# A change to a kernel

A Trainium2 kernel in raw Bass. Each change is traced through the code before it is run; then its result is given, and at the end why.

## The inputs

From the reference program:

~~~python
D_MODEL = 1024
BATCH = 1
SEQ = 1024
DEPTH = 2
DEC_BATCH = 8
DEC_SEQ = 4
PAST_LEN = 256
PAGE_SIZE = 128
N_A_LAYERS = DEPTH // 2
N_B_LAYERS = DEPTH - N_A_LAYERS
SGU_CHUNK = 128
SGU_GROUPS = 8
SGU_GROUP_DIM = D_MODEL // SGU_GROUPS
N_HEADS = 16
HEAD_DIM = D_MODEL // N_HEADS
SB_BLOCK = 128
SB_BIAS_INIT = -8.0
D_FF = ((8 * D_MODEL // 3 + 255) // 256) * 256
NORM_EPS = 1e-6
kernel_name = 'yoco_sgu_stickbreaking_decode_step'
_drawn_inputs = setup_inputs
def setup_inputs(seed: int = 0) -> dict:
    key = jax.random.key(seed)
    ks = jax.random.split(key, 24)
    n_pages = PAST_LEN // PAGE_SIZE
    n_used = DEC_BATCH * n_pages
    n_phys = (n_used * 5) // 4
    def w(k, shape, fan_in):
        return jax.random.normal(k, shape, jnp.float32) * (fan_in ** -0.5)
    def gain(k, shape):
        return 1.0 + 0.02 * jax.random.normal(k, shape, jnp.float32)
    perm = jax.random.permutation(ks[4], n_phys)[:n_used]
    page_table = perm.reshape(DEC_BATCH, n_pages).astype(jnp.int32)
    return {
        'x_prompt': jax.random.normal(ks[0], (BATCH, SEQ, D_MODEL), jnp.float32),
        'x_sample': jax.random.normal(ks[1], (DEC_BATCH, DEC_SEQ, D_MODEL), jnp.float32),
        'cache_k': jax.random.normal(ks[2], (n_phys, PAGE_SIZE, N_HEADS, HEAD_DIM), jnp.float32),
        'cache_v': jax.random.normal(ks[3], (n_phys, PAGE_SIZE, N_HEADS, HEAD_DIM), jnp.float32),
        'page_table': page_table,
        'norm_mix_g': gain(ks[5], (DEPTH, D_MODEL)),
        'a_w_in': w(ks[6], (N_A_LAYERS, D_MODEL, 2 * D_MODEL), D_MODEL),
        'a_v_g': gain(ks[7], (N_A_LAYERS, D_MODEL)),
        'a_ws': w(ks[8], (N_A_LAYERS, SGU_GROUPS, SGU_CHUNK, SGU_CHUNK), SGU_CHUNK),
        'a_bs': 1.0 + 0.02 * jax.random.normal(ks[9], (N_A_LAYERS, SGU_GROUPS, SGU_CHUNK), jnp.float32),
        'a_w_out': w(ks[10], (N_A_LAYERS, D_MODEL, D_MODEL), D_MODEL),
        'kv_norm_g': gain(ks[11], (D_MODEL,)),
        'w_k': w(ks[12], (D_MODEL, D_MODEL), D_MODEL),
        'w_v': w(ks[13], (D_MODEL, D_MODEL), D_MODEL),
        'b_w_q': w(ks[14], (N_B_LAYERS, D_MODEL, D_MODEL), D_MODEL),
        'b_sb_bias': SB_BIAS_INIT + 0.1 * jax.random.normal(ks[21], (N_B_LAYERS, N_HEADS), jnp.float32),
        'b_w_o': w(ks[15], (N_B_LAYERS, D_MODEL, D_MODEL), D_MODEL),
        'norm_ffn_g': gain(ks[16], (DEPTH, D_MODEL)),
        'w_gate': w(ks[17], (DEPTH, D_MODEL, D_FF), D_MODEL),
        'w_up': w(ks[18], (DEPTH, D_MODEL, D_FF), D_MODEL),
        'w_down': w(ks[19], (DEPTH, D_FF, D_MODEL), D_FF),
        'norm_final_g': gain(ks[20], (D_MODEL,)),
    }
def setup_inputs(seed=0):
    import zlib
    import numpy as np
    out = dict(_drawn_inputs(seed))
    spreads = {}
    factors = {'cache_k': 6.479,
     'cache_v': 5.131,
     'a_v_g': 8.328,
     'a_bs': 4.701,
     'kv_norm_g': 7.724,
     'b_w_q': 4.004,
     'b_sb_bias': 8.0,
     'norm_ffn_g': 3.193,
     'norm_final_g': 8.565}
    for name, (base, spread) in spreads.items():
        noise = np.random.default_rng([zlib.crc32(name.encode()), seed]).standard_normal(out[name].shape)
        drawn = base * np.exp(spread * noise) if base else spread * noise
        out[name] = __import__('jax').numpy.asarray(drawn.astype(out[name].dtype))
    for name, factor in factors.items():
        out[name] = (out[name] * factor).astype(out[name].dtype)
    return out
~~~

## The kernel

This version passes the check below. Parts that the changes do not touch are left out, as marked.

~~~python
from contextlib import ExitStack
import concourse.bass as bass
from concourse import mybir
P = 128
F32 = mybir.dt.float32
F32R = mybir.dt.float32r
I32 = mybir.dt.int32
ALU = mybir.AluOpType
ACT = mybir.ActivationFunctionType
D = 1024
KT = D // P
SEQ = 1024
DB, DL = 8, 4
RS = DB * DL
R = SEQ + RS
RT = SEQ // P
NC = 3
CH = R // NC
# ... lines 19 to 21 left out
FT = DFF // P
FG = FT // 2
# ... lines 24 to 26 left out
TB = 512
# ... lines 28 to 30 left out
Q_FFN = [24, 24 + 6 * FG + 24 + 8]
# ... lines 32 to 40 left out
T_END = T_FFN[1] + 12 * FG
X_LOAD = 0
X_NORM = [3 + 2 * RT + 1]
X_NORM.append(X_NORM[0] + NC)
X_VT = X_NORM[1] + NC
X_NORM.append(X_VT + 3 * KT)
X_NORM.append(X_NORM[2] + NC)
# ... lines 48 to 55 stand in the diff
    s = 11 + 2 * g if g < 6 else 16 + g
    return u, s
def freed_by():
    f = {}
# ... lines 60 to 66 left out
    for q0, t0 in zip(Q_FFN, T_FFN):
# ... lines 68 to 81 left out
LATER = [u for u, (b, j, e, c0) in enumerate(UNITS) if j > 0]
# ... lines 83 to 85 left out
K_ROWS_AT = [10, 11, 12]
V_ROWS_AT = [20, 21, 22]
S_START = 7
S_SCORES = [8, 9, 10, 11]
# ... lines 90 to 95 stand in the diff
        return (p, c, s - lag) if s - lag < NU else None
    return (p - 1, 1 - c, s - lag + NU) if not isinstance(p, int) or p > 0 else None
def yoco_step(nc, x_prompt, x_sample, cache_k, cache_v, page_table, norm_mix_g, a_w_in, a_v_g, a_ws, a_bs, a_w_out,
              kv_norm_g, w_k, w_v, b_w_q, b_sb_bias, b_w_o, norm_ffn_g, w_gate, w_up, w_down, norm_final_g,
              y_prompt, y_sample, k_prompt, v_prompt, k_sample, v_sample, sgu_v):
    ds = bass.ds
    n_phys = cache_k.shape[0]
    with ExitStack() as ctx:
        def sb(name, shape, dt=F32, where=ctx):
            return where.enter_context(nc.sbuf_tensor(name, shape, dt))
# ... lines 106 to 113 stand in the diff
        w_hi = sb("w_hi", [P, 2, D], F32R)
        w_lo = sb("w_lo", [P, 2, D], F32R)
        ident = sb("ident", [P, P])
        ident_r = sb("ident_r", [P, P], F32R)
        neg_ones = sb("neg_ones", [P, P])
        neg_tri = sb("neg_tri", [P, P])
        mask_r = sb("mask_r", [P, P], F32R)
        gains = sb("gains", [P, 7 * KT])
        ones_col = sb("ones_col", [P, KT])
# ... lines 123 to 128 stand in the diff
            bs_b = sb("bs_b", [P, KT, P], where=sgu)
            with ExitStack() as load:
                x_in = sb("x_in", [P, RT, D], where=load)
                xs_in = sb("xs_in", [RS, D], where=load)
                ws_in = sb("ws_in", [P, KT, P], where=load)
                gain_rows = sb("gain_rows", [7 * KT, P], where=load)
                load_sq = sb("load_sq", [P, 2, R], where=load)
            v_all = sb("v_all", [P, KT, R], where=sgu)
            ev = sb("ev", [P, 2, R], where=sgu)
# ... lines 138 to 140 left out
        with ExitStack() as ffn:
# ... lines 142 to 145 left out
            gate = sb("gate", [P, 2, R], where=ffn)
            up = sb("up", [P, 2, R], where=ffn)
        o_all = h
        with ExitStack() as att:
# ... lines 150 to 157 left out
            k_page = sb("k_page", [P, DB * PAGES, P], where=att)
            k_page_t = sb("k_page_t", [P, 2, PG, P], where=att)
            v_page = sb("v_page", [P, DB * PAGES, P], where=att)
            q_blk = sb("q_blk", [P, DB, 2 * DL], where=att)
            s_fn = sb("s_fn", [P, 3, SC], where=att)
            s_sp = s_a = s_fn
            s_bias = sb("s_bias", [1, DB, 2, DL], where=att)
            s_mask = sb("s_mask", [RS, DB, 2, DL], where=att)
            page_ids = sb("page_ids", [1, DB * PAGES], I32, att)
# ... lines 167 to 175 stand in the diff
        gain_in = sem("gain_in")
        ws_in_s = sem("ws_in_s")
        x_in_s = [sem(f"x_in_s{i}") for i in range(RT + 1)]
# ... lines 179 to 183 left out
        tile_done = sem("tile_done")
        tile_out = sem("tile_out")
        aux_done = sem("aux_done")
        aux_out = sem("aux_out")
        sq_done = sem("sq_done")
        sq_added = sem("sq_added")
        r_done = sem("r_done")
# ... lines 191 to 223 left out
        kp_in = sem("kp_in")
# ... lines 225 to 230 left out
        s_c = sem("s_c")
        s_ad = sem("s_ad")
        s_pv = sem("s_pv")
# ... lines 234 to 240 stand in the diff
            return ap.rearrange("p (c j) -> p c j", c=NC)
        def slot(q):
            for q0 in Q_FFN:
                if q0 <= q < q0 + 6 * FG and (q - q0) % 4 >= 2:
                    return w_hi2[:, (q - q0) % 2], w_lo2[:, (q - q0) % 2]
# ... lines 246 to 254 left out
        ys2 = y_sample.rearrange("b l d -> (b l) d")
# ... lines 256 to 259 left out
        def _(sync):
# ... lines 261 to 270 left out
            sync.dma_start(xs_in[:], x_sample.rearrange("b l d -> (b l) d")).then_inc(x_in_s[RT], 16)
# ... lines 272 to 296 left out
            def ffn_loads(layer):
                q0, wg, wu, wd = Q_FFN[layer], w_gate[layer], w_up[layer], w_down[layer]
                for n in range(4):
                    load(q0 + n, col_slab(wu if n % 2 else wg, n // 2), n % 2)
                with sync.Fori(0, FG - 1) as g:
                    for n in range(4):
                        load(q0 + 4 + 6 * g + n, col_slab(wu if n % 2 else wg, 2 * g + 2 + n // 2), n % 2)
                    for n in range(2):
                        load(q0 + 8 + 6 * g + n, row_slab(wd, 2 * g + n), n)
                for n in range(2):
                    load(q0 + 6 * FG - 2 + n, row_slab(wd, FT - 2 + n), n)
            ffn_loads(0)
            kqv = (w_k, b_w_q[0], w_v)
            for n in range(3):
                load(Q_KQV + n, col_slab(kqv[n], 0), n % 2)
            for n in range(2):
                load(Q_KQV + 3 + n, col_slab(kqv[n], 1), (3 + n) % 2)
            sync.wait_ge(tile_done, T_KQV)
            sync.dma_start(page_ids[:], page_table.rearrange("(o b) n -> o (b n)", o=1)).then_inc(ids_in, 16)
            sync.wait_ge(ids_in, 16)
            def load_pages(cache, p, dst, landed, used=None, value=None):
                for n in range(DB * PAGES):
                    page = sync.value_load(page_ids[0:1, n:n + 1], min_val=0, max_val=n_phys - 1)
                    if n == 0 and used is not None:
# ... lines 321 to 323 left out
            def next_pages(p):
                load_pages(ck2, p + 1, k_page, kp_in, aux_done, X_ATT + 10 * p + 4)
# ... lines 326 to 340 left out
            load(Q_O - 1, col_slab(w_v, PAIRS - 1), (Q_O - 1) % 2)
            next_pages(PAIRS - 2)
            with sync.Fori(0, KT // 2) as i:
# ... lines 344 to 349 stand in the diff
            gp.memset(ident[:], 0.0)
            gp.memset(neg_ones[:], -1.0)
            gp.memset(neg_tri[:], -1.0)
            gp.memset(scratch[:, 0:P], 0.0)
            gp.memset(eps[:], EPS)
# ... lines 355 to 365 left out
            gp.tensor_copy(mask_r[:], scratch[:, 0:P]).then_inc(pool_const, 1)
            for n in range(2):
                pool.wait_ge(aux_out, X_LOAD + 2 + n)
# ... lines 369 to 371 left out
            def split(q, step, i, par, gain, scaled, ring=2, used=tile_done):
# ... lines 373 to 381 left out
                if gain is None:
                    one = ones_col[:].unsqueeze(2).to_broadcast([P, KT, P])
                    gp.tensor_tensor(hi, raw, one, ALU.mult).then_inc(w_hi_done, 1)
                else:
                    g8 = gains[:, KT * gain:KT * gain + KT].unsqueeze(2).to_broadcast([P, KT, P])
                    gp.tensor_tensor(hi, raw, g8, ALU.mult).then_inc(w_hi_done, 1)
                    gp.tensor_tensor(raw, raw, g8, ALU.mult).then_inc(w_scaled, 1)
# ... lines 389 to 392 left out
            pool.wait_ge(aux_out, X_LOAD + 1)
# ... lines 394 to 408 left out
            def ffn_splits(layer, gain, scaled):
                q0 = Q_FFN[layer]
# ... lines 411 to 424 left out
                for n in range(16 + 6 * (FG - 3), 6 * FG):
                    split(q0 + n, 0, 0, n % 2, None, 0, 4)
# ... lines 427 to 429 left out
                scaled += 1
                split(Q_KQV + n, 0, 0, n, (G_KV, G_MIX1)[n], scaled)
            for n in range(2, 5):
                scaled += 1
                split(Q_KQV + n, 0, 0, n % 2, (G_KV, G_MIX1, G_KV)[n % 3], scaled)
            pool.wait_ge(tile_done, T_KQV)
            gp.memset(s_mask[:], 0.0).then_inc(s_mask_done, 1)
            pool.wait_ge(s_mask_done, 1)
            gp.affine_select(out=s_mask[:], in_=s_mask[:], pattern=[[DL, DB], [0, 2], [1, DL]], compare_op=ALU.is_gt,
                             fill=MASKED, base=0, channel_multiplier=-1).then_inc(s_mask_done, 1)
            pool.wait_ge(s_mask_done, 2)
            gp.affine_select(out=s_mask[:], in_=s_mask[:], pattern=[[-DL, DB], [0, 2], [0, DL]], compare_op=ALU.is_ge,
# ... lines 442 to 462 left out
        def _(pe):
            mm = nc.tensor.matmul
            def bank_free(t):
                if not isinstance(t, int) or t >= 2:
                    pe.wait_ge(tile_out, t - 1)
            def project(t, par, q, slab, first_input=None):
# ... lines 469 to 472 left out
                for k in range(KT):
# ... lines 474 to 476 left out
                    for n, (w, x) in enumerate(((hi, in_hi), (hi, in_lo), (lo, in_hi))):
                        for c in range(NC):
                            last = mm(out[:, c, 0:CH], w[:, ks], x[:, k, c * CH:c * CH + CH],
                                      start=(k == 0 and n == 0), stop=(k == KT - 1 and n == 2))
                last.then_inc(tile_done, 1)
            def aux_free(x):
                if not isinstance(x, int) or x >= 2:
                    pe.wait_ge(aux_out, x - 1)
            def row_sums(event):
                pe.wait_ge(sq_added, KT * (event + 1))
                for c in range(NC):
                    x = X_NORM[event] + c
                    aux_free(x)
                    mm(aux[:, x % 2, 0:CH], neg_ones[:], scratch[:, c * CH:c * CH + CH],
                       start=True, stop=True).then_inc(aux_done, 1)
            def to_rows(src, x, par):
                for rnd in range(3):
                    aux_free(x + rnd)
                    bank = aux[:, (par + rnd) % 2, :]
                    if rnd < 2:
                        for c in range(4):
                            at = (4 * rnd + c) * P
                            last = nc.tensor.transpose(bank[:, c * P:c * P + P], src[:, at:at + P], ident[:])
                    else:
                        last = nc.tensor.transpose(bank[0:RS, 0:P], src[:, SEQ:R], ident[:])
                    last.then_inc(aux_done, 1)
# ... lines 503 to 506 left out
            for n in range(2):
                aux_free(1 + n)
                for c in range(4):
                    last = nc.tensor.transpose(aux[:, (1 + n) % 2, c * P:c * P + P], ws_in[:, 4 * n + c, :], ident[:])
                last.then_inc(aux_done, 1)
            for r in range(RT):
                pe.wait_ge(x_in_s[r], 16)
                for n in range(2):
                    x = 3 + 2 * r + n
                    aux_free(x)
                    for c in range(4):
                        at = (4 * n + c) * P
                        last = nc.tensor.transpose(aux[:, x % 2, c * P:c * P + P], x_in[:, r, at:at + P], ident[:])
                    last.then_inc(aux_done, 1)
            pe.wait_ge(x_in_s[RT], 16)
            x = 3 + 2 * RT
            aux_free(x)
            for k in range(KT):
                last = nc.tensor.transpose(aux[:, x % 2, k * RS:k * RS + RS], xs_in[:, k * P:k * P + P],
                                           ident[0:RS, 0:RS])
            last.then_inc(aux_done, 1)
# ... lines 528 to 539 left out
            def spatial(g, par, t, tpar):
                pe.wait_ge(aux_out, X_VT + 3 * g + 3)
# ... lines 542 to 547 left out
                mm(out[:, SEQ:R], v_row[0:RS, par, RT, :], w32.rearrange("p o t -> p (o t)"),
                   start=True, stop=True).then_inc(tile_done, 1)
# ... lines 550 to 560 left out
            def projections(t0, q0, first_input):
                project(t0, 0, q0, q0, first_input)
                project(t0 + 1, 1, q0 + 1, q0 + 1)
                with pe.Fori(1, KT // 2) as i:
# ... lines 565 to 573 stand in the diff
                        bank_free(t + n)
                        out = ps[:, 3 * (n % 2):3 * (n % 2) + 3, :]
                        ns = slice(n * P, n * P + P)
                        for f in range(2):
                            hi, lo = slot(slab + f)
                            for m, (w, x) in enumerate(((hi, hid_hi), (hi, hid_lo), (lo, hid_hi))):
                                for c in range(NC):
# ... lines 581 to 586 stand in the diff
                    project(t0 + n, n % 2, q0 + n, q0 + n)
                with pe.Fori(0, (FG - 1) // 2) as i:
                    for c in range(2):
                        for n in range(4):
# ... lines 591 to 597 stand in the diff
            zs = ps[:, 5, 0:3 * SC]
            os_ = ps[:, 5, 3 * SC:4 * SC]
            def scores(p, c, u):
                b, j, e, c0 = UNITS[u]
# ... lines 602 to 606 left out
                last = mm(z, k_t[rows, c, P * j:P * j + P], q_t[rows, c, TB * b + c0:TB * b + TB],
                          start=True, stop=not diag, skip_group_check=True)
                if diag:
                    last = mm(z[:, 0:P], ident_r[:], mask_r[:], start=False, stop=True, skip_group_check=True)
                last.then_inc(z_done, 1)
            def take_later(p, c, u):
                b, j, e, c0 = UNITS[u]
                bank = ps[:, u % 4, :]
# ... lines 615 to 622 left out
            def values(p, c, u):
# ... lines 624 to 626 left out
                if u == 0:
                    pe.wait_ge(aux_out, X_ATT + 10 * p)
# ... lines 629 to 633 left out
            def rows_round(src, x, rnd):
                pe.wait_ge(aux_out, x)
                if rnd < 2:
                    for i in range(4):
                        at = (4 * rnd + i) * P
                        last = nc.tensor.transpose(tr[:, i * P:i * P + P], src[:, at:at + P], ident[:])
                else:
                    last = nc.tensor.transpose(tr[0:RS, 0:P], src[:, SEQ:R], ident[:])
                last.then_inc(aux_done, 1)
            def sample_scores(p, c, rnd):
                pe.wait_ge(aux_out, X_ATT + 10 * p + rnd + 1)
                for i in range(PG):
                    b, j = divmod(PG * rnd + i, PAGES)
                    at = j * SC + b * 2 * DL
                    last = mm(zs[:, at:at + 2 * DL], k_page_t[:, rnd % 2, i, :], q_blk[:, b, :],
                              start=False, stop=False, skip_group_check=True)
                if rnd == 3:
                    last = mm(zs[0:RS, 2 * SC:3 * SC], k_t[:, c, SEQ:R], q_blk[:].rearrange("p b l -> p (b l)"),
                              start=False, stop=False, skip_group_check=True)
                last.then_inc(s_scored, 1)
            def extras(p, c, s, more):
                if more and s in PROJ_AT:
# ... lines 656 to 663 left out
                    for k in range(KT):
                        ks = slice(k * P, k * P + P)
                        for m, (w, x) in enumerate(((hi, in_hi), (hi, in_lo), (lo, in_hi))):
                            last = mm(pj, w[:, ks], x[:, k, chunk * CH:chunk * CH + CH],
                                      start=(k == 0 and m == 0), stop=(k == KT - 1 and m == 2))
                    last.then_inc(chunk_done, 1)
                if s in PAGE_AT:
# ... lines 671 to 674 left out
                    for i in range(PG):
                        last = nc.tensor.transpose(tr[:, i * P:i * P + P], k_page[:, PG * rnd + i, :], ident[:])
# ... lines 677 to 705 left out
                if s == S_VALUES:
# ... lines 707 to 709 left out
                    for n in range(DB * PAGES):
                        b, j = divmod(n, PAGES)
                        at = b * 2 * DL
                        last = mm(os_[:, at:at + 2 * DL], v_page[:, n, :], s_a[:, j, at:at + 2 * DL],
                                  start=False, stop=(n == DB * PAGES - 1), skip_group_check=True)
                    last.then_inc(s_pv, 1)
# ... lines 716 to 730 left out
            pe.wait_ge(tile_out, T_KQV + 3)
            for rnd in range(3):
                rows_round(k_t[:, 0, :], X_KV + rnd, rnd)
            for rnd in range(3):
                rows_round(scratch, X_KV + 3 + rnd, rnd)
# ... lines 736 to 738 left out
                for c in range(2):
                    pair(2 * i + c + 1, 1 - c)
            pair(PAIRS - 1, 1, more=False)
# ... lines 742 to 751 stand in the diff
            def squares(k, src, buf, src_sem, value):
                act.wait_ge(src_sem, value)
                if not isinstance(k, int) or k >= 2:
                    act.wait_ge(sq_added, k - 1)
                fn(buf, src, ACT.Square).then_inc(sq_done, 1)
            def rms(event):
                for c in range(NC):
                    x = X_NORM[event] + c
                    act.wait_ge(aux_done, x + 1)
                    fn(scratch[:, c * CH:c * CH + CH], aux[:, x % 2, 0:CH], ACT.Sqrt, bias=eps[:, 0:1],
                       scale=-1.0 / D).then_inc(aux_out, 1)
            def rows_out(x, par, dst):
                for rnd in range(3):
                    act.wait_ge(aux_done, x + rnd + 1)
                    bank = aux[:, (par + rnd) % 2, :]
                    if rnd < 2:
                        nc.scalar.copy(dst[:, 4 * rnd:4 * rnd + 4, :],
                                       bank.rearrange("p (c m) -> p c m", c=4)).then_inc(aux_out, 1)
                    else:
                        nc.scalar.copy(dst[0:RS, RT, :], bank[0:RS, 0:P]).then_inc(aux_out, 1)
            def high(k, src, slot_k):
                nc.scalar.copy(in_hi[:, slot_k, :], src).then_inc(hi_done, 1)
            act.wait_ge(aux_done, 1)
            nc.scalar.copy(gains[:], aux[:, 0, 0:7 * KT]).then_inc(aux_out, 1)
            for n in range(2):
                act.wait_ge(aux_done, 2 + n)
                nc.scalar.copy(ws_t[:, 4 * n:4 * n + 4, :],
                               aux[:, (1 + n) % 2, :].rearrange("p (c m) -> p c m", c=4)).then_inc(aux_out, 1)
            for r in range(RT):
                for n in range(2):
                    x = 3 + 2 * r + n
                    act.wait_ge(aux_done, x + 1)
                    nc.scalar.copy(h[:, 4 * n:4 * n + 4, r * P:r * P + P],
                                   aux[:, x % 2, :].rearrange("p (c m) -> p c m", c=4)).then_inc(aux_out, 1)
            x = 3 + 2 * RT
            act.wait_ge(aux_done, x + 1)
            nc.scalar.copy(h[:, :, SEQ:R], aux[:, x % 2, 0:KT * RS].rearrange("p (k m) -> p k m", k=KT))\
                .then_inc(aux_out, 1)
            act.wait_ge(aux_out, x + 1)
# ... lines 791 to 794 left out
            for n in range(KT):
                act.wait_ge(tile_out, n + 1)
                fn(v_all[:, n, :], ev[:, n % 2, :], ACT.Gelu).then_inc(v_act, 1)
                squares(KT + n, v_all[:, n, :], ev[:, n % 2, :], v_act, n + 1)
            def gelu_u(g, par, t):
                act.wait_ge(tile_out, t + 1)
                if not isinstance(g, int) or g >= 2:
                    act.wait_ge(y_ready, g - 1)
                fn(u_t[:, par, :], ev[:, par, :], ACT.Gelu).then_inc(u_act, 1)
# ... lines 804 to 806 left out
            def v_rows_out(g, par, turn, done_t):
                if done_t is not None:
                    act.wait_ge(tile_done, done_t)
                    act.wait_ge(sgu_out[par], 16 * turn)
                rows_out(X_VT + 3 * g, (X_VT + 3 * par) % 2, v_row[:, par])
                act.wait_ge(aux_out, X_VT + 3 * g + 3)
                act.dma_start(sgu2[:, ds(g * P, P)], v_row[0:RS, par, RT, :]).then_inc(sgu_out[par], 16)
# ... lines 814 to 824 left out
            for g in range(KT):
                act.wait_ge(y_ready, g + 1)
                if g == 0:
# ... lines 828 to 840 stand in the diff
                def hidden(t, f, buf, ff, free_t):
                    act.wait_ge(tile_out, t + 1)
                    fn(gate[:, ff, :], gate[:, ff, :], ACT.Silu).then_inc(silu_done, 1)
                    act.wait_ge(prod_done, FT * layer + f + 1)
                    if free_t is not None:
                        act.wait_ge(tile_done, free_t)
                    nc.scalar.copy(hid_hi[:, buf, ff, :], up[:, ff, :]).then_inc(hid_hi_done, 1)
                for ff in range(2):
                    hidden(t0 + 2 * ff, ff, 0, ff, None)
                for ff in range(2):
                    hidden(t0 + 4 + 2 * ff, 2 + ff, 1, ff, None)
                with act.Fori(0, (FG - 3) // 2) as i:
                    for c in range(2):
                        for ff in range(2):
                            hidden(t0 + 16 + 24 * i + 12 * c + 2 * ff, 4 + 4 * i + 2 * c + ff, c, ff,
                                   t0 + 16 + 24 * i + 12 * c)
# ... lines 857 to 863 stand in the diff
            rms(3)
            tr = aux[:, 1, :]
            zs = ps[:, 5, 0:3 * SC]
            def exp_part(p, c, u):
# ... lines 868 to 870 left out
                fn(z, z, ACT.Exp).then_inc(e_done, 1)
            def log_part(p, c, u):
# ... lines 873 to 875 left out
                fn(z, z, ACT.Ln, bias=1.0).then_inc(l_done, 1)
# ... lines 877 to 883 left out
            def rows_round_out(x, rnd, dst):
                act.wait_ge(aux_done, x + 1)
                if rnd < 2:
                    nc.scalar.copy(dst[:, 4 * rnd:4 * rnd + 4, :],
                                   tr.rearrange("p (c m) -> p c m", c=4)).then_inc(aux_out, 1)
                else:
                    nc.scalar.copy(dst[0:RS, RT, :], tr[0:RS, 0:P]).then_inc(aux_out, 1)
            def write_rows(p, x, src, to_prompt, to_sample, written):
                act.wait_ge(aux_out, x + 1)
                act.dma_start(rows_of(to_prompt[:, ds(p * P, P)]), src[:, 0:RT, :]).then_inc(written, 16)
                act.dma_start(to_sample[:, ds(p * P, P)], src[0:RS, RT, :]).then_inc(written, 16)
            def extras(p, c, s, more):
                if s in PAGE_AT:
# ... lines 897 to 901 left out
                    act.wait_ge(aux_done, X_ATT + 10 * p + rnd + 1)
                    nc.scalar.copy(k_page_t[:, rnd % 2], tr.rearrange("p (c m) -> p c m", c=4)).then_inc(aux_out, 1)
# ... lines 904 to 921 left out
                if s == S_LOG:
                    act.wait_ge(s_m, p + 1)
                    fn(s_fn[:], s_fn[:], ACT.Exp).then_inc(s_e, 1)
                    act.wait_ge(s_e, p + 1)
                    fn(s_fn[:], s_fn[:], ACT.Ln, bias=1.0).then_inc(s_l, 1)
                if s == S_LATER:
                    act.wait_ge(s_c, p + 1)
                    fn(s_a[:].rearrange("p j n -> p (j n)"), zs, ACT.Exp).then_inc(s_ad, 1)
# ... lines 930 to 953 left out
            act.wait_ge(s_out, PAIRS)
            for n in range(KT):
                act.wait_ge(kept, n + 1)
# ... lines 957 to 973 stand in the diff
            def low(k, src, slot_k):
                dve.wait_ge(hi_done, k + 1)
                vec.tensor_tensor(in_lo[:, slot_k, :], src, as32(in_hi[:, slot_k, :]), ALU.subtract)\
                    .then_inc(in_ready, 1)
            def add_squares(k, buf, first):
                dve.wait_ge(sq_done, k + 1)
                if first:
                    vec.tensor_copy(scratch[:], buf).then_inc(sq_added, 1)
                else:
                    dve.wait_ge(sq_added, k)
                    vec.tensor_tensor(scratch[:], scratch[:], buf, ALU.add).then_inc(sq_added, 1)
            def row_scale(event, dst):
                dve.wait_ge(aux_out, X_NORM[event] + NC)
                vec.reciprocal(dst[:], scratch[:]).then_inc(r_done, 1)
                dve.wait_ge(r_done, event + 1)
            def scaled_out(t, par, dst):
                dve.wait_ge(tile_done, t + 1)
                vec.tensor_tensor(chunks(dst), ps[:, 3 * par:3 * par + 3, 0:CH], chunks(r_row[:]), ALU.mult)\
                    .then_inc(tile_out, 1)
# ... lines 993 to 1006 left out
            for g in range(KT):
                vec.scalar_tensor_tensor(v_all[:, g, :], v_all[:, g, :], gains[:, KT * G_V + g:KT * G_V + g + 1],
                                         r_v[:], ALU.mult, ALU.mult).then_inc(v_normed, 1)
            scaled_out(9, 1, ev[:, 1, :])
            dve.wait_ge(const_in, 32)
            def gated(g, par, t, tpar):
                dve.wait_ge(tile_done, t + 1)
# ... lines 1014 to 1016 left out
                vec.tensor_tensor(vg[:, 0:SEQ].rearrange("p (c t) -> p c t", t=P),
                                  s[:, 0:SEQ].rearrange("p (c t) -> p c t", t=P),
                                  bg.to_broadcast([P, RT, P]), ALU.add).then_inc(s_added, 1)
                vec.tensor_tensor(vg[:, SEQ:R].rearrange("p (b t) -> p b t", t=DL),
                                  s[:, SEQ:R].rearrange("p (b t) -> p b t", t=DL),
                                  bg[:, :, 0:DL].to_broadcast([P, DB, DL]), ALU.add).then_inc(tile_out, 1)
                dve.wait_ge(tile_out, t + 1)
                dve.wait_ge(s_added, g + 1)
                dve.wait_ge(u_act, g + 1)
                vec.tensor_tensor(vg, vg, u_t[:, par, :], ALU.mult).then_inc(y_ready, 1)
            with dve.Fori(0, 3) as i:
                for c in range(2):
                    dve.wait_ge(u_act, 2 * i + c + 1)
                    scaled_out(10 + 4 * i + 2 * c, 0, ev[:, c, :])
                    gated(2 * i + c, c, 11 + 4 * i + 2 * c, 1)
            gated(6, 0, 22, 0)
# ... lines 1033 to 1047 stand in the diff
                row_scale(event, r_row)
                def hidden(t, f, buf, ff):
                    scaled_out(t, 0, gate[:, ff, :])
                    scaled_out(t + 1, 1, up[:, ff, :])
                    dve.wait_ge(tile_out, t + 2)
                    dve.wait_ge(silu_done, FT * layer + f + 1)
                    vec.tensor_tensor(up[:, ff, :], gate[:, ff, :], up[:, ff, :], ALU.mult).then_inc(prod_done, 1)
                    dve.wait_ge(hid_hi_done, FT * layer + f + 1)
                    vec.tensor_tensor(hid_lo[:, buf, ff, :], up[:, ff, :], as32(hid_hi[:, buf, ff, :]),
                                      ALU.subtract).then_inc(hid_ready, 1)
                for ff in range(2):
                    hidden(t0 + 2 * ff, ff, 0, ff)
                with dve.Fori(0, (FG - 1) // 2) as i:
                    for c in range(2):
                        for ff in range(2):
                            hidden(t0 + 4 + 24 * i + 12 * c + 2 * ff, 2 + 4 * i + 2 * c + ff, (c + 1) % 2, ff)
                        for n in range(KT):
# ... lines 1065 to 1071 stand in the diff
            row_scale(3, r_row)
            zs = ps[:, 5, 0:3 * SC]
            def capped(p, c, u):
                b, j, e, c0 = UNITS[u]
# ... lines 1076 to 1078 left out
                vec.tensor_scalar(z_fn[:, u % 2, c0:TB], ps[:, u % 4, c0:TB], pair_bias[:, c, e:e + 1], SP_CAP,
                                  ALU.add, ALU.min).then_inc(m_done, 1)
            def softplus(p, c, u):
# ... lines 1082 to 1096 left out
                if not first:
                    dve.wait_ge(sum_done, NL * p + LATER.index(u - 2) + 1)
                    last = vec.tensor_tensor(new[:, c1:TB], sp_sum[:, e, (j + 1) % 2, c1:TB], sp[:, u % 3, c1:TB],
                                             ALU.add)
                if c1 > c0:
                    last = vec.tensor_copy(new[:, c0:c1], sp[:, u % 3, c0:c1])
                last.then_inc(sum_done, 1)
# ... lines 1104 to 1108 left out
            def extras(p, c, s, more):
                if more and s in PROJ_AT:
# ... lines 1111 to 1117 left out
                    if r == 6:
                        dve.wait_ge(aux_done, X_ATT + 10 * p)
                    dve.wait_ge(chunk_done, 9 * p + r + 1)
                    if n == 1:
                        vec.scalar_tensor_tensor(dst, aux[:, 0, 0:CH], HD ** -0.5, r_row[:, cols], ALU.mult,
                                                 ALU.mult).then_inc(chunk_out, 1)
# ... lines 1124 to 1133 left out
                if s == S_VALUES:
                    dve.wait_ge(s_pv, p + 1)
                    for e in range(2):
                        rows = slice(HD * e, HD * e + HD)
                        src = ps[rows, 5, 3 * SC:4 * SC].rearrange("p (b c) -> p b c", b=DB)
                        last = vec.tensor_copy(o_all[rows, ds(p, 1), SEQ:R].rearrange("p o (b l) -> p (o b) l", b=DB),
                                               src[:, :, DL * e:DL * e + DL])
                    last.then_inc(s_out, 1)
# ... lines 1142 to 1145 left out
            def pair(p, c, more=True):
# ... lines 1147 to 1149 left out
                vec.tensor_copy(pair_bias[:, c, :], head_bias[:, ds(2 * p, 2)]).then_inc(bias_done, 1)
                for e in range(2):
                    rows = slice(HD * e, HD * e + HD)
                    vec.tensor_copy(q_blk[rows, :, DL * e:DL * e + DL],
                                    q_t[rows, c, SEQ:R].rearrange("p (b l) -> p b l", b=DB)).then_inc(q_blk_done, 1)
                vec.tensor_scalar(s_bias[:], head_bias[0:1, ds(2 * p, 2)].unsqueeze(1).unsqueeze(3)
                                  .to_broadcast([1, DB, 2, DL]), -1.0, None, ALU.mult).then_inc(q_blk_done, 1)
# ... lines 1157 to 1167 left out
            dve.wait_ge(tile_done, T_KQV + 2)
            t = (T_KQV + 1) % 2
            vec.scalar_tensor_tensor(chunks(q_t[:, 0, :]), ps[:, 3 * t:3 * t + 3, 0:CH],
                                     HD ** -0.5, chunks(r_row[:]), ALU.mult, ALU.mult).then_inc(tile_out, 1)
            scaled_out(T_KQV + 2, T_KQV % 2, scratch[:])
            vec.memset(q_blk[:], 0.0).then_inc(q_blk_zero, 1)
            dve.wait_ge(q_blk_zero, 1)
            dve.wait_ge(tile_out, T_KQV + 3)
# ... lines 1176 to 1178 left out
                    pair(2 * i + c + 1, 1 - c)
            pair(PAIRS - 1, 1, more=False)
            for n in range(KT):
# ... lines 1182 to 1193 stand in the diff
_OUTS = [(1, SEQ, D), (DB, DL, D), (1, SEQ, HEADS, HD), (1, SEQ, HEADS, HD), (DB, DL, HEADS, HD),
         (DB, DL, HEADS, HD), (1, DB, DL, D)]
def kernel(**inputs):
# ... lines 1197 to 1201 left out
    for name in _INS:
        a = _np.ascontiguousarray(inputs[name])
        arrays[f"in_{name}_dram"] = a
        args.append(nc.dram_tensor(f"in_{name}_dram", a.shape, mybir.dt.from_np(a.dtype), kind="ExternalInput").ap())
    for i, shape in enumerate(_OUTS):
        args.append(nc.dram_tensor(f"out_{i}_dram", shape, F32, kind="ExternalOutput").ap())
# ... lines 1208 to 1210 left out
~~~

## The check

Each version is built for the chip and then run in the instruction-level simulator with its race detector on. The run must end, and the outputs must be finite and agree with the reference within bounds. A version can fail by a data race, a semaphore race, a deadlock, NaN or inf, wrong values, a read of memory that it has not written, or a refusal by the build. The simulator fills memory that was never written with NaN and refuses most reads of bytes that still belong to an earlier tile.

## Change 1, to the kernel above

~~~diff
--- before.py
+++ after.py
@@ -48,8 +48,8 @@
 X_KV = X_NORM[3] + NC
 X_ATT = X_KV + 6
 X_NORM.append(X_ATT + 10 * PAIRS - 6)
-X_NORM.append(X_NORM[4] + NC)
-X_Y = X_NORM[5] + NC
+X_Y = X_NORM[4] + NC
+X_FINAL = X_Y + 3 * KT
 G_MIX0, G_MIX1, G_V, G_KV, G_FFN0, G_FFN1, G_FINAL = range(7)
 def tile_of_gate(g):
     u = 8 + g if g < 2 else 10 + 2 * (g - 2)
@@ -90,6 +90,7 @@
 S_CAP, S_LOG, S_SOFT, S_LATER, S_VALUES = 11, 12, 13, 14, 15
 OUT1_AT, OUT0_AT = 18, 2
 PG = 4
+Y_DVE = 5
 SC = DB * 2 * DL
 def lagging(p, c, s, lag):
     if s >= lag:
@@ -106,8 +107,6 @@
         def sem(name):
             return ctx.enter_context(nc.semaphore(name))
         h = sb("h", [P, KT, R])
-        in_hi = sb("in_hi", [P, KT, R], F32R)
-        in_lo = sb("in_lo", [P, KT, R], F32R)
         r_row = sb("r_row", [P, R])
         scratch = sb("scratch", [P, R])
         w_raw = sb("w_raw", [P, 2, D])
@@ -123,6 +122,10 @@
         eps = sb("eps", [P, 1])
         head_bias = sb("head_bias", [P, HEADS])
         pair_bias = sb("pair_bias", [P, 2, 2])
+        r_col = sb("r_col", [P, RT + 1])
+        inputs = ExitStack()
+        in_hi = sb("in_hi", [P, KT, R], F32R, inputs)
+        in_lo = sb("in_lo", [P, KT, R], F32R, inputs)
         with ExitStack() as sgu:
             ws_t = sb("ws_t", [P, KT, P], where=sgu)
             ws_s = sb("ws_s", [RS, KT, RS], where=sgu)
@@ -167,9 +170,11 @@
         with ExitStack() as out_proj:
             h_kept = sb("h_kept", [P, KT, R], where=out_proj)
             o_sq = sb("o_sq", [P, 2, R], where=out_proj)
+        inputs.close()
         with ExitStack() as fin:
-            y_t = sb("y_t", [P, 2, R], where=fin)
-            y_row = sb("y_row", [P, 2, RT + 1, P], where=fin)
+            y_t = sb("y_t", [P, KT, R], where=fin)
+            y_row = sb("y_row", [P, RT, D], where=fin)
+        ys_row = r_row[0:RS, 0:D]
         ps = ctx.enter_context(nc.psum_tensor("ps", [P, 6, TB], F32))
         aux = ctx.enter_context(nc.psum_tensor("aux", [P, 2, TB], F32))
         const_in = sem("const_in")
@@ -234,7 +239,10 @@
         s_out = sem("s_out")
         kept = sem("kept")
         y_done = sem("y_done")
-        y_out = [sem("y_out0"), sem("y_out1")]
+        r_root = sem("r_root")
+        y_dve = sem("y_dve")
+        y_act = sem("y_act")
+        y_out = sem("y_out")
         def tile_ps(t):
             return ps[:, 3 * (t % 2):3 * (t % 2) + 3, :]
         def chunks(ap):
@@ -344,6 +352,10 @@
                 for c in range(2):
                     load(Q_O + 2 * i + c, col_slab(b_w_o[0], 2 * i + c), c)
             ffn_loads(1)
+            for c in range(Y_DVE):
+                sync.wait_ge(y_dve, c + 1)
+                sync.dma_start(y_prompt[0, c * P:c * P + P, :], y_row[:, c, :]).then_inc(y_out, 16)
+            sync.wait_ge(y_out, 16 * (RT + 1))
         @block.gpsimd
         def _(pool):
             gp = nc.gpsimd
@@ -565,9 +577,12 @@
                     for c in range(2):
                         project(t0 + 2 * i + c, c, q0 + 2 * i + c, q0 + c)
             projections(T_WOUT, Q_WOUT, 8)
+            def result_to_rows(n):
+                pe.wait_ge(y_done, n + 1)
+                to_rows(y_t[:, n, :], X_Y + 3 * n, (X_Y + 3 * n) % 2)
             def ffn(layer, first_input, event):
                 t0, q0 = T_FFN[layer], Q_FFN[layer]
-                def down(t, g, g_at, buf, q, slab):
+                def down(t, g, g_at, buf, q, slab, with_result=False):
                     pe.wait_ge(hid_ready, FT * layer + 2 * g_at + 2)
                     pe.wait_ge(w_ready, q + 2)
                     for n in range(KT):
@@ -581,6 +596,8 @@
                                     last = mm(out[:, c, 0:CH], w[:, ns], x[:, buf, f, c * CH:c * CH + CH],
                                               start=(f == 0 and m == 0), stop=(f == 1 and m == 2))
                         last.then_inc(tile_done, 1)
+                        if with_result and n >= 2:
+                            result_to_rows(n - 2)
                 project(t0, 0, q0, q0, first_input)
                 row_sums(event)
                 for n in range(1, 4):
@@ -591,7 +608,7 @@
                             project(t0 + 4 + 24 * i + 12 * c + n, n % 2, q0 + 4 + 12 * i + 6 * c + n,
                                     q0 + 4 + 6 * c + n)
                         down(t0 + 8 + 24 * i + 12 * c, c, 2 * i + c, c, q0 + 8 + 12 * i + 6 * c, q0 + 8 + 6 * c)
-                down(t0 + 12 * FG - 8, 0, FG - 1, 0, q0 + 6 * FG - 2, q0 + 6 * FG - 2)
+                down(t0 + 12 * FG - 8, 0, FG - 1, 0, q0 + 6 * FG - 2, q0 + 6 * FG - 2, layer == 1)
             ffn(0, 16, 2)
             tr = aux[:, 1, :]
             pj = aux[:, 0, 0:CH]
@@ -742,10 +759,14 @@
             pe.wait_ge(aux_out, X_NORM[4])
             projections(T_O, Q_O, 32)
             ffn(1, 40, 4)
-            row_sums(5)
-            for n in range(KT):
-                pe.wait_ge(y_done, n + 1)
-                to_rows(y_t[:, n % 2, :], X_Y + 3 * n, (X_Y + 3 * n) % 2)
+            for n in range(KT - 2, KT):
+                result_to_rows(n)
+            pe.wait_ge(sq_added, KT * 6)
+            aux_free(X_FINAL)
+            for c in range(RT):
+                mm(aux[:, X_FINAL % 2, c:c + 1], scratch[:, c * P:c * P + P], neg_ones[:, 0:1], start=True, stop=True)
+            mm(aux[0:RS, X_FINAL % 2, RT:RT + 1], scratch[:, SEQ:R], neg_ones[:, 0:1],
+               start=True, stop=True).then_inc(aux_done, 1)
         @block.scalar
         def _(act):
             fn = nc.scalar.activation
@@ -828,13 +849,32 @@
                     act.wait_ge(tile_done, tile_of_gate(KT - 1)[0] + 1)
                 high(8 + g, v_all[:, g, :], g)
             def residual(t0, k0, buf, last_t):
-                for n in range(KT):
-                    squares(k0 + n, h[:, n, :], buf[:, n % 2, :], tile_out, t0 + n + 1)
-                if last_t is not None:
+                early = last_t <= t0
+                act_sq = lambda n: squares(k0 + n, h[:, n, :], buf[:, n % 2, :], tile_out, t0 + n + 1)
+                if early:
+                    act.wait_ge(tile_done, last_t)
+                for n in range(KT if early else KT - 1):
+                    act_sq(n)
+                    if early:
+                        high(0, h[:, n, :], n)
+                if not early:
                     act.wait_ge(tile_done, last_t)
                     for n in range(KT):
+                        if n == KT - 1:
+                            act.wait_ge(tile_out, t0 + KT)
                         high(0, h[:, n, :], n)
+                    act_sq(KT - 1)
             residual(T_WOUT, 16, ev, T_WOUT + KT)
+            def result_rows_out(n):
+                for rnd in range(3):
+                    x = X_Y + 3 * n + rnd
+                    act.wait_ge(aux_done, x + 1)
+                    bank = aux[:, x % 2, :]
+                    if rnd < 2:
+                        nc.scalar.copy(y_row[:, 4 * rnd:4 * rnd + 4, n * P:n * P + P],
+                                       bank.rearrange("p (c m) -> p c m", c=4)).then_inc(aux_out, 1)
+                    else:
+                        nc.scalar.copy(ys_row[:, n * P:n * P + P], bank[0:RS, 0:P]).then_inc(aux_out, 1)
             def ffn(layer, event, last):
                 t0 = T_FFN[layer]
                 rms(event)
@@ -857,7 +897,14 @@
                 t = t0 + 4 + 12 * (FG - 2)
                 for ff in range(2):
                     hidden(t + 2 * ff, FT - 2 + ff, 0, ff, t)
-                residual(t0 + 12 * FG - 8, 24 if layer == 0 else 40, gate, None if last else t0 + 12 * FG - 8)
+                if not last:
+                    residual(t0 + 12 * FG - 8, 24, gate, t0 + 12 * FG - 8)
+                    return
+                for n in range(KT + 1):
+                    if n < KT:
+                        squares(40 + n, h[:, n, :], gate[:, n % 2, :], tile_out, t0 + 12 * FG - 8 + n + 1)
+                    if n >= 1:
+                        result_rows_out(n - 1)
             for n in range(2):
                 act.wait_ge(sgu_out[n], 16 * KT // 2)
             ffn(0, 2, False)
@@ -957,17 +1004,18 @@
                 high(0, o_all[:, n, :], n)
             residual(T_O, 32, o_sq, T_O + KT)
             ffn(1, 4, True)
-            rms(5)
-            yp_t = y_prompt[0].rearrange("(c p) m -> p c m", p=P)
-            for n in range(KT):
-                if n >= 2:
-                    act.wait_ge(y_out[n % 2], 32 * (n // 2))
-                rows_out(X_Y + 3 * n, (X_Y + 3 * n) % 2, y_row[:, n % 2])
-                act.wait_ge(aux_out, X_Y + 3 * n + 3)
-                act.dma_start(yp_t[:, :, n * P:n * P + P], y_row[:, n % 2, 0:RT, :]).then_inc(y_out[n % 2], 16)
-                act.dma_start(ys2[:, n * P:n * P + P], y_row[0:RS, n % 2, RT, :]).then_inc(y_out[n % 2], 16)
-            for n in range(2):
-                act.wait_ge(y_out[n], 32 * KT // 2)
+            act.wait_ge(aux_done, X_FINAL + 1)
+            fn(r_col[:, 0:RT], aux[:, X_FINAL % 2, 0:RT], ACT.Sqrt, bias=eps[:, 0:1], scale=-1.0 / D)
+            fn(r_col[0:RS, RT:RT + 1], aux[0:RS, X_FINAL % 2, RT:RT + 1], ACT.Sqrt, bias=eps[0:RS, 0:1],
+               scale=-1.0 / D).then_inc(r_root, 1)
+            act.wait_ge(aux_out, X_FINAL)
+            act.wait_ge(r_done, 7)
+            for n, c in enumerate(range(Y_DVE, RT)):
+                nc.scalar.mul(y_row[:, c, :], y_row[:, c, :], r_col[:, c:c + 1]).then_inc(y_act, 1)
+                act.wait_ge(y_act, n + 1)
+                act.dma_start(y_prompt[0, c * P:c * P + P, :], y_row[:, c, :]).then_inc(y_out, 16)
+            act.wait_ge(y_dve, Y_DVE + 1)
+            act.dma_start(ys2[:], ys_row).then_inc(y_out, 16)
         @block.vector
         def _(dve):
             vec = nc.vector
@@ -1033,15 +1081,25 @@
             gated(7, 1, 23, 1)
             for g in range(KT):
                 low(8 + g, v_all[:, g, :], g)
-            def residual(t0, k0, buf, first_in, old=h):
+            def residual(t0, k0, buf, first_in, old=h, early=False):
                 for n in range(KT):
                     dve.wait_ge(tile_done, t0 + n + 1)
                     vec.tensor_tensor(chunks(h[:, n, :]), chunks(old[:, n, :]), ps[:, 3 * (n % 2):3 * (n % 2) + 3, 0:CH],
                                       ALU.add).then_inc(tile_out, 1)
-                    add_squares(k0 + n, buf[:, n % 2, :], n == 0)
-                if first_in is not None:
+                    if first_in is None:
+                        dve.wait_ge(tile_out, t0 + n + 1)
+                        vec.tensor_scalar(y_t[:, n, :], h[:, n, :], gains[:, KT * G_FINAL + n:KT * G_FINAL + n + 1],
+                                          None, ALU.mult).then_inc(y_done, 1)
+                    if n >= 1:
+                        add_squares(k0 + n - 1, buf[:, (n - 1) % 2, :], n == 1)
+                        if early:
+                            low(first_in + n - 1, h[:, n - 1, :], n - 1)
+                if early:
+                    low(first_in + KT - 1, h[:, KT - 1, :], KT - 1)
+                elif first_in is not None:
                     for n in range(KT):
                         low(first_in + n, h[:, n, :], n)
+                add_squares(k0 + KT - 1, buf[:, (KT - 1) % 2, :], False)
             residual(T_WOUT, 16, ev, 16)
             def ffn(layer, event, first_in):
                 t0 = T_FFN[layer]
@@ -1065,7 +1123,7 @@
                             dve.wait_ge(tile_done, t0 + 8 + 24 * i + 12 * c + n + 1)
                             vec.tensor_tensor(chunks(h[:, n, :]), chunks(h[:, n, :]),
                                               ps[:, 3 * (n % 2):3 * (n % 2) + 3, 0:CH], ALU.add).then_inc(tile_out, 1)
-                residual(t0 + 12 * FG - 8, 24 if layer == 0 else 40, gate, first_in)
+                residual(t0 + 12 * FG - 8, 24 if layer == 0 else 40, gate, first_in, early=layer == 0)
             for n in range(2):
                 dve.wait_ge(sgu_out[n], 16 * KT // 2)
             ffn(0, 2, 24)
@@ -1182,12 +1240,15 @@
                 low(32 + n, o_all[:, n, :], n)
             residual(T_O, 32, o_sq, 40, h_kept)
             ffn(1, 4, None)
-            row_scale(5, r_row)
-            for n in range(KT):
-                if n >= 2:
-                    dve.wait_ge(aux_done, X_Y + 3 * (n - 1))
-                vec.scalar_tensor_tensor(y_t[:, n % 2, :], h[:, n, :], gains[:, KT * G_FINAL + n:KT * G_FINAL + n + 1],
-                                         r_row[:], ALU.mult, ALU.mult).then_inc(y_done, 1)
+            dve.wait_ge(r_root, 1)
+            vec.reciprocal(r_col[:, 0:RT], r_col[:, 0:RT]).then_inc(r_done, 1)
+            vec.reciprocal(r_col[0:RS, RT:RT + 1], r_col[0:RS, RT:RT + 1]).then_inc(r_done, 1)
+            dve.wait_ge(r_done, 7)
+            dve.wait_ge(aux_out, X_FINAL)
+            for c in range(Y_DVE):
+                vec.tensor_scalar(y_row[:, c, :], y_row[:, c, :], r_col[:, c:c + 1], None, ALU.mult)\
+                    .then_inc(y_dve, 1)
+            vec.tensor_scalar(ys_row, ys_row, r_col[0:RS, RT:RT + 1], None, ALU.mult).then_inc(y_dve, 1)
 _INS = ['x_prompt', 'x_sample', 'cache_k', 'cache_v', 'page_table', 'norm_mix_g', 'a_w_in', 'a_v_g', 'a_ws', 'a_bs',
         'a_w_out', 'kv_norm_g', 'w_k', 'w_v', 'b_w_q', 'b_sb_bias', 'b_w_o', 'norm_ffn_g', 'w_gate', 'w_up',
         'w_down', 'norm_final_g']
~~~

### Trace

1. Hunks in order.
 - X_Y takes X_NORM[4]+NC, X_FINAL = X_Y+24, and X_NORM shrinks to indices 0..4.
 - Y_DVE = 5.
 - in_hi and in_lo move to a new ExitStack `inputs`, and r_col [P, 9] is new.
 - `inputs.close()` comes before `fin`. y_t becomes [P, 8, 1056], y_row [P, 8, 1024], and ys_row aliases r_row.
 - Semaphores r_root, y_dve, y_act and y_out are new; the two-entry y_out list goes.
 - Sync: five stores and a final wait.
 - PE: result_to_rows inside the last `down`, then nine one-column matmuls into aux.
 - ACT: residual is reordered with an early form, result_rows_out is new, and the final scaling and stores are new.
 - DVE: residual is reordered, y_t is formed per tile, then r_col reciprocals and the scaling.

2. Space. One [P, 8, 1056] fp32 tensor is 33,792 B per partition, so in_hi plus in_lo take 67,584 B. y_t (33,792) plus y_row (32,768) take 66,560 B, which fits the freed range. `inputs` is opened after r_col and closed after out_proj, so y_t falls on in_hi's bytes and y_row on in_lo's. The only lasting growth is r_col, 36 B. The peak scope has omitted lines, and the growth is small.

3. Can y_t be written while PE still reads in_hi? DVE writes y_t[:, 0] after `dve.wait_ge(tile_done, t0 + n + 1)` with t0 = T_FFN[1]+12*FG-8. Every projection tile of layer 1 precedes that count. The Trainium skill's TensorE page says MATMULs complete in program order, so all reads of in_hi have ended. ACT writes y_row only after aux_done of transposes that follow those tiles. DVE's own in_lo writes reach ACT through in_ready, PE and aux_done. Both reuses are ordered.

4. ys_row over r_row. The last readers are the scaled_out calls in DVE's final hidden, which then does `dve.wait_ge(tile_out, t + 2)`. ACT's first ys_row write follows aux_done of a transpose that waited y_done, which is later on DVE. row_scale(5), which would have rewritten r_row, is gone. Columns 0..1023 are written by n = 0..7 before `dve.wait_ge(aux_out, X_FINAL)` lets DVE read them.

5. Does the last `down` lock up?
 - n=0,1: plain tiles. n=2: tile 2, then result_to_rows(0), which needs y_done 1 from DVE trip 0; that trip needed only tile 0.
 - Its third round needs aux_out X_Y+1, which is ACT's result_rows_out(0) at loop index 1, after squares(41). Those need tile_out t0+2 (DVE trip 1, tile 1) and sq_added 40, already met.
 - Middle, n=5: result_to_rows(3) needs y_done 4 (trip 3), and ACT index 4 with squares(44) needs tile_out t0+5 (tile 4, issued) and sq_added 43, meaning index 42 added in DVE trip 3. Trip 4's own add of index 43 needs squares(43), from ACT index 3, whose result_rows_out(2) follows that square.
 - Last: n=7 does result_to_rows(5); rows 6 and 7 come after ffn. ACT index 7 does squares(47) then rows 6, and index 8 does rows 7.
 - Every wait points at work already issued or independent. No cycle.

6. Bank counts. to_rows uses par = (X_Y+3n)%2, so its bank is x%2, and result_rows_out reads `aux[:, x % 2, :]`. aux_free(x) needs aux_out x-1, so round x-2 has been copied before its bank is rewritten, and PE and ACT hold different banks. X_FINAL waits for X_FINAL-1 copies, freeing its bank; the other may still be read by ACT harmlessly. One aux_done increment follows, matching `act.wait_ge(aux_done, X_FINAL + 1)`.

7. The final sums. `pe.wait_ge(sq_added, KT * 6)` is 48; the indices run 0..47, the last being add_squares(47) at the end of DVE residual. rms(5) is gone, so scratch still holds the squares. With lhsT = scratch[:, 128 tokens] and rhs = neg_ones[:, 0:1], out[token] is minus the sum over features, and scale -1/D makes it positive. Each matmul has start=True on the same bank; the PSUM page says that clears bits and not data, and nothing accumulates, so columns 0..7 survive, and column 8 on partitions 0..31 too. Operands are fp32 and output is PSUM fp32.

8. r_col. Column 8 is written, inverted and read only on partitions 0..31. The first Sqrt carries no increment; the second carries r_root. ACT is strict FIFO per the PSUM page and increments fire on completion, so r_root covers both. r_done: row_scale events 0..4 give 5, since each waits event+1, and two reciprocals make 7, the value both engines await.

9. The early residual, layer 0. On ACT, last_t equals t0, so early holds; DVE passes `early=layer == 0`. ACT waits for all projections, then squares n and high n. DVE trip n adds square n-1 and then does low n-1, which needs ACT trip n-1 and tile_out t0+n. Could in_lo be overwritten during a read? low waits hi_done, itself after ACT's tile_done wait. `down` reads hid buffers and not in_hi. For layer 1 ACT has its own loop, and first_in is None.

10. The late form, T_WOUT and T_O. last_t = t0+8 exceeds t0. ACT does squares 0..6, waits all tiles, does highs 0..6, then `tile_out t0 + KT`, high 7 and square 7. DVE trip 7 adds square 6, already done; lows follow the highs; the add of square 7 is last. ACT's square 7 needs index 5 added, in trip 6. hi_done order is unchanged. PE's row_sums come after a project that needs in_ready and not sq_added.

11. The first scratch copy now runs at trip 1. Earlier writes of scratch by ACT are ordered by row_scale's aux_out wait, and its read by r_done.

12. Layout and stores. A transpose gives [token, feature], and y_row[:, 4*rnd:4*rnd+4, n*P:…] holds token c*128+p, feature n*128+m, matching `y_prompt[0, c * P:c * P + P, :]`. DVE scales chunks 0..4, ACT 5..7. y_out gets 5+3+1 = 9 DMAs, 144 in all, equal to 16*(RT+1), and the only wait is for that total. y_dve reaches 6; ACT awaits 6 for ys_row. Each ACT store follows y_act n+1.

13. Operand forms. `nc.scalar.mul` takes r_col[:, c:c+1]; the ScalarE page allows a [128,1] pointer scale on ACTIVATE, though the builder's signature is not printed, which is the small remainder. tensor_scalar with a [P,1] pointer is ordinary on VectorE.

14. Weighing. No fault was found. The riskiest new access is y_t and y_row over in_hi and in_lo, closed by `dve.wait_ge(tile_done, t0 + n + 1)`. Next is the interleaving in the last `down`, whose counts run through. The forecast is a pass.

Verdict before the run: it passes the check (chance of passing: 89 in 100).

### Result

The version failed with a data race.

~~~text
RaceCondition: Single-core race (core 0)
WRITE(k_page) without proper synchronization with prior op READ(gate) which is DVE instruction #299, but this WRITE is only synchronized with DVE instructions through #298. The current op is SDMA packets on HWDGE queue of SP (qSPDynamicHW) engines 0,1,2,3,4,5,6,7,8,9,10,11,12,13,14,15 (#123 on engine 0).
Prior Instruction I-13956 : DVE TensorTensor wait:S[sq_added]>=31 out=[dt.float32@scratch_set:[[1056, 128], [1, 1056]]] in=[dt.float32@scratch_set:[[1056, 128], [1, 1056]], dt.float32@gate_set+1056:[[2112, 128], [1, 1056]]] op=AluOpType.add  update:S[sq_added]++1
Current Instruction I-288 :  SP DMACopy out=[dt.float32@k_page_set+256:[[2048, 128], [1, 128]], R64[SP_bcreg0_lo:SP_bcreg0_hi]] in=[dt.float32@in_cache_k_dram_set:R[SP_tmp_286][[1024, 128], [1, 128]], R64[SP_bcreg0_lo:SP_bcreg0_hi]] queue=qSPDynamicHW mode=Copy oob_is_err=True cce_op=AluOpType.bypass single_packet=False ant_dge_precooked=True  update:S[kp_in]+=16
~~~

## Trying a fix

The prior read is `add_squares(31)`: it waits `sq_added` >= 31 and reads gate at +1056, which is `gate[:, 1, :]`. The current write is an SP page load into `k_page`, which reuses gate's bytes. Layer 0's residual now issues `low(31)` before this add. The moved last line, `add_squares(k0 + KT - 1, ...)`, is the fault: DVE's #298 is likely that low, published through `in_ready`, the K/Q/V projection and the weight-slab waits, while nothing on SP's path counts #299. The original adds preceded every low. A repair must put the last add before the last low. One more SP wait would protect only `k_page`; the late form has the same tail with `ev` and `o_sq`, whose bytes later tensors reuse, so both forms are reordered.

~~~diff
--- before.py
+++ after.py
@@ -1095,10 +1095,10 @@
                         if early:
                             low(first_in + n - 1, h[:, n - 1, :], n - 1)
-                if early:
-                    low(first_in + KT - 1, h[:, KT - 1, :], KT - 1)
-                elif first_in is not None:
-                    for n in range(KT):
+                if first_in is not None and not early:
+                    for n in range(KT - 1):
                         low(first_in + n, h[:, n, :], n)
                 add_squares(k0 + KT - 1, buf[:, (KT - 1) % 2, :], False)
+                if first_in is not None:
+                    low(first_in + KT - 1, h[:, KT - 1, :], KT - 1)
             residual(T_WOUT, 16, ev, 16)
             def ffn(layer, event, first_in):
~~~

The last `in_ready` increment now follows the last buffer read, so the chain that covered #298 covers the add as well. Counts are unchanged. No cycle appears: ACT's last square needs only the add two indices earlier, and in the late form high 7 and square 7 wait on nothing after low 6. The remaining risk is a second fault in the final stage, which the stopped run may not have reached; its counts and byte reuse agree with the printed code. Chance of passing: 83 in 100.

The patched version passed the check.

The pass confirms that putting the last add before the last `low` cures the race; the patched version was not run on a chip. The last `low` no longer runs ahead of that add, while lows 0 to 6 of both forms still do. The late-form reorder, a guess about left-out reuse of `ev` and `o_sq`, was not tested alone. "would protect only `k_page`" is too narrow: Sync's later DMAs follow such a wait too. "A repair must put the last add before the last low" is too strict: a Sync wait for `sq_added` 32 before the page loads would order the reported write as well. The path from `in_ready` to Sync's page loads runs through left-out lines of `load` and `split`, so its steps are inferred; the message shows only that the write is ordered after #298.

## Why change 1 failed

The rule that decides the case, from the message: a write must be synchronized with another engine's last read of the bytes it replaces. Semaphore counts that come out right do not supply that order.

In the passing kernel `sync.wait_ge(tile_done, T_KQV)` says nothing of `sq_added` either. The bytes were protected because the increment that the projection awaits came after the buffer's last read.

The Trainium skill calls unsynced concurrent access a real hazard, so the missing order is real on a chip.

The trace in hindsight. Step 9 went wrong. It asked only "Could in_lo be overwritten during a read?" and answered that "`down` reads hid buffers and not in_hi". It had noted the new order of adds and lows, but never asked which bytes the delayed add reads (`gate`) or who takes them next (`att`). Step 10 likewise recorded "the add of square 7 is last" and checked only that counts are met, not the lifetimes of `ev` and `o_sq`; no run showed a race there. Steps 2 to 4 examined reuse only for the new `fin` tensors and `ys_row`.

It was assumed that moving an add behind the lows matters only to waits on `sq_added`. The printed code gave reason to look further: `gate` has `where=ffn`, `k_page` has `where=att`, and no printed Sync line waits on `sq_added`. The conclusion in step 14, "No fault was found", falls with this. So does its ranking of `y_t` and `y_row` over `in_hi` and `in_lo` as "The riskiest new access": the run named `gate` and `k_page`. The counts in step 5 recount correctly.

To carry over. When a change moves a buffer's last read behind the instruction whose semaphore later work waits on, check every tensor that reuses those bytes: each write to those bytes must be ordered after the moved read, not merely after the earlier neighbour on the same engine.
